# A change to a kernel

A Trainium2 kernel in Tile. Each change is traced through the code before it is run; then its result is given, and at the end why.

## The inputs

From the reference program:

~~~python
D_MODEL = 1024
BATCH = 1
SEQ = 256
DEPTH = 2
HEAD_DIM = 64
N_HEADS = D_MODEL // HEAD_DIM
HEADS_A = (N_HEADS * 3) // 8
HEADS_B = N_HEADS // 4
HEADS_C = N_HEADS - HEADS_A - HEADS_B
D_A = HEADS_A * HEAD_DIM
D_B = HEADS_B * HEAD_DIM
D_C = HEADS_C * HEAD_DIM
D_MIX = D_A + D_B + D_C
D_PROJ = 2 * D_A + 2 * D_B + 3 * D_C
CONV_A_WIDTH = 31
CONV_C_WIDTH = 3
CHUNK = 128
D_FF = 128 * ((8 * D_MODEL // 3 + 127) // 128)
RMS_EPS = 1e-6
LN_EPS = 1e-5
SPLITS = [int(s) for s in np.cumsum([D_A, D_A, D_B, D_B, D_C, D_C, D_C])[:-1]]
kernel_name = "hybrid_conformer_gmlp_shortconv_macaron"
_first_inputs = setup_inputs
_narrow_inputs = setup_inputs
~~~

The reference program's inputs, by name, type and shape:

~~~text
x: float32 [1, 256, 1024]
ffn1_norm: float32 [2, 1024]
ffn1_w_gate: float32 [2, 1024, 2816]
ffn1_w_up: float32 [2, 1024, 2816]
ffn1_w_down: float32 [2, 2816, 1024]
mix_norm: float32 [2, 1024]
w_in: float32 [2, 1024, 2432]
conv_a_w: float32 [2, 31, 384]
conv_a_b: float32 [2, 384]
ln_a_g: float32 [2, 384]
ln_a_b: float32 [2, 384]
ln_v_g: float32 [2, 256]
ln_v_b: float32 [2, 256]
w_s: float32 [2, 4, 128, 128]
b_s: float32 [2, 4, 128]
conv_c_w: float32 [2, 3, 384]
w_out: float32 [2, 1024, 1024]
ffn2_norm: float32 [2, 1024]
ffn2_w_gate: float32 [2, 1024, 2816]
ffn2_w_up: float32 [2, 1024, 2816]
ffn2_w_down: float32 [2, 2816, 1024]
final_norm: float32 [1024]
~~~

## The kernel

This version passes the check below.

~~~python
from contextlib import ExitStack
import concourse.bass as bass
import concourse.tile as tile
from concourse import mybir
from concourse.masks import make_identity
from concourse._compat import with_exitstack
F32 = mybir.dt.float32
F32R = mybir.dt.float32r
I32 = mybir.dt.int32
AF = mybir.ActivationFunctionType
ALU = mybir.AluOpType
PSUM = bass.MemoryType.PSUM
P = 128
L = 2
D = 1024
T = 256
DT = D // P
FF = 2816
FT = FF // P
NA, NB, NC = 3, 2, 3
NIN = 2 * NA + 2 * NB + 3 * NC
HB = 4
CHUNK = 128
NCH = T // CHUNK
WA = 31
WC = 3
RMS_EPS = 1e-6
LN_EPS = 1e-5
RSQRT_SEED = float(0x5F3759DF)
COL = {}
_n = 0
for _name, _w in (
    ("ffn1_norm", DT), ("mix_norm", DT), ("ffn2_norm", DT),
    ("conv_a_w", NA * WA), ("conv_a_b", NA), ("ln_a_g", NA), ("ln_a_b", NA),
    ("ln_v_g", NB), ("ln_v_b", NB), ("conv_c_w", NC * WC),
):
    COL[_name] = _n
    _n += _w
LCOLS = _n
NCOLS = L * LCOLS + DT
A_VAL, A_GATE, B_U, B_V = 0, NA, 2 * NA, 2 * NA + NB
C_B = 2 * NA + 2 * NB
C_C, C_X = C_B + NC, C_B + 2 * NC
IN_ORDER = [t for i in range(NA) for t in (A_GATE + i, A_VAL + i)]
IN_ORDER += [B_V + i for i in range(NB)] + [B_U + i for i in range(NB)]
IN_ORDER += [t for i in range(NC) for t in (C_C + i, C_X + i, C_B + i)]
PAGE_BLOCKS = 8
PAGE = PAGE_BLOCKS * P
PER_LOAD = 2
AHEAD = 8
BACK = 6
@with_exitstack
def hybrid_trunk(ctx, tc, x_t, par, w_st, b_s, wts, out):
    nc = tc.nc
    const = ctx.enter_context(tc.tile_pool(name="const", bufs=1))
    raws = ctx.enter_context(tc.tile_pool(name="raws", bufs=3))
    parts = ctx.enter_context(tc.tile_pool(name="parts", bufs=10))
    acts = ctx.enter_context(tc.tile_pool(name="acts", bufs=1))
    work = ctx.enter_context(tc.tile_pool(name="work", bufs=44))
    tmp = ctx.enter_context(tc.tile_pool(name="tmp", bufs=2))
    ps_mm = ctx.enter_context(tc.tile_pool(name="ps_mm", bufs=6, space=PSUM))
    ps_sm = ctx.enter_context(tc.tile_pool(name="ps_sm", bufs=2, space=PSUM))
    pages = []
    state = {"next": 0, "at": 0}
    n_pages = wts.shape[0] * PER_LOAD
    def load_pages():
        n = state["next"] // PER_LOAD
        raw = raws.tile([P, PER_LOAD, PAGE], F32, tag="raw", name=f"raw{n}")
        src = wts[n].rearrange("p (a c) -> p a c", c=PAGE)
        if n < 2:
            for i in range(PER_LOAD):
                nc.sync.dma_start(raw[:, i, :], src[:, i, :])
        else:
            nc.sync.dma_start(raw, src)
        for i in range(PER_LOAD):
            hi = parts.tile([P, PAGE], F32R, tag="hi", name=f"hi{n}_{i}")
            lo = parts.tile([P, PAGE], F32R, tag="lo", name=f"lo{n}_{i}")
            nc.scalar.copy(hi, raw[:, i, :])
            nc.vector.tensor_sub(lo, raw[:, i, :], hi)
            pages.append((hi, lo))
        state["next"] += PER_LOAD
    def weights(n):
        at = state["at"]
        state["at"] += n
        last = (at + n - 1) // PAGE_BLOCKS
        while state["next"] < min(last + 1 + AHEAD, n_pages):
            load_pages()
        got = []
        for i in range(at, at + n):
            hi, lo = pages[i // PAGE_BLOCKS]
            c = i % PAGE_BLOCKS * P
            got.append((hi[:, c:c + P], lo[:, c:c + P]))
        return got
    def mm(ps, w, act, ks, first, last):
        for k in ks:
            (wh, wl), (xh, xl) = w[k], act[k]
            nc.tensor.matmul(ps, wh, xh, start=k == first, stop=False)
            nc.tensor.matmul(ps, wh, xl, start=False, stop=False)
            nc.tensor.matmul(ps, wl, xh, start=False, stop=k == last)
    x = [acts.tile([P, T], F32, tag=f"x{d}", name=f"x{d}") for d in range(DT)]
    xall = x_t.rearrange("p (d t) -> p d t", t=T)
    par_sb = const.tile([P, NCOLS], F32, name="par_sb")
    nc.scalar.dma_start(par_sb, par)
    for d in range(DT):
        nc.scalar.dma_start(x[d], xall[:, d, :])
    ident = const.tile([P, P], F32, name="ident")
    make_identity(nc, ident)
    ones = const.tile([P, 1], F32, name="ones")
    nc.vector.memset(ones, 1.0)
    ones_sq = const.tile([P, P], F32, name="ones_sq")
    nc.gpsimd.memset(ones_sq, 1.0)
    wst = const.tile([P, L, HB, CHUNK], F32, name="wst")
    bsb = const.tile([P, L, NB, CHUNK], F32, name="bsb")
    apad = [const.tile([P, WA - 1 + T], F32, name=f"apad{i}") for i in range(NA)]
    zpad = [const.tile([P, WC - 1 + T], F32, name=f"zpad{i}") for i in range(NC)]
    for t, n in [(t, WA - 1) for t in apad] + [(t, WC - 1) for t in zpad]:
        nc.gpsimd.memset(t[:, :n], 0.0)
    def load_gating():
        nc.scalar.dma_start(wst, w_st)
        nc.gpsimd.affine_select(
            out=wst, in_=wst, pattern=[[0, L * HB], [1, CHUNK]],
            compare_op=ALU.is_ge, fill=0.0, base=0, channel_multiplier=-1,
        )
        for l in range(L):
            for h in range(HB):
                nc.scalar.dma_start(
                    bsb[(h % 2) * 64:(h % 2) * 64 + 64, l, h // 2, :],
                    b_s[l, h:h + 1, :].broadcast_to([64, CHUNK]),
                )
    def col(l, name, i):
        c = (L * LCOLS if name == "final_norm" else l * LCOLS + COL[name]) + i
        return par_sb[:, c:c + 1]
    def rsqrt_rows(ps, scale, eps, name):
        m = tmp.tile([P, 2], F32, tag="rs_m", name=f"{name}_m")
        nc.vector.tensor_scalar(m, ps, scale, eps, ALU.mult, ALU.add)
        yi = tmp.tile([P, 2], I32, tag="rs_i", name=f"{name}_i")
        nc.vector.tensor_scalar(yi, m.bitcast(I32), -0.5, RSQRT_SEED, ALU.mult, ALU.add)
        y = yi.bitcast(F32)
        for it in range(3):
            a = tmp.tile([P, 2], F32, tag="rs_a", name=f"{name}_a{it}")
            b = tmp.tile([P, 2], F32, tag="rs_b", name=f"{name}_b{it}")
            y2 = tmp.tile([P, 2], F32, tag="rs_y", name=f"{name}_y{it}")
            nc.vector.scalar_tensor_tensor(a, y, -0.5, y, ALU.mult, ALU.mult)
            nc.vector.tensor_mul(b, a, m)
            nc.vector.scalar_tensor_tensor(y2, b, 1.5, y, ALU.add, ALU.mult)
            y = y2
        pb = ps_sm.tile([P, T], F32, tag="sm", name=f"{name}_pb")
        for h in range(2):
            nc.tensor.matmul(
                pb[:, h * P:(h + 1) * P], y[:, h:h + 1].broadcast_to([P, P]), ident,
                start=True, stop=True,
            )
        return pb
    def token_sums(tiles, name):
        ps = ps_sm.tile([P, 2], F32, tag="sm", name=f"{name}_ps")
        for h in range(2):
            for n, t in enumerate(tiles):
                nc.tensor.matmul(
                    ps[:, h:h + 1], t[:, h * P:(h + 1) * P], ones,
                    start=n == 0, stop=n == len(tiles) - 1,
                )
        return ps
    class Norm:
        def __init__(self, l, name):
            self.l, self.name, self.act = l, name, {}
            self.id = f"{name}{l}"
            self.sums = []
        def feed(self, d, split=True):
            if split:
                g = col(self.l, self.name, d)
                xh = acts.tile([P, T], F32R, tag=f"xh{d}", name=f"{self.id}_xh{d}")
                xl = acts.tile([P, T], F32R, tag=f"xl{d}", name=f"{self.id}_xl{d}")
                nc.scalar.activation(xh, x[d], AF.Copy, scale=g)
                nc.vector.scalar_tensor_tensor(xl, x[d], g, xh, ALU.mult, ALU.subtract)
                self.act[d] = (xh, xl)
            tag, bufs = ("sq0", 2) if d == 0 else ("sq", 3)
            sq = tmp.tile([P, T], F32, tag=tag, bufs=bufs, name=f"{self.id}_sq{d}")
            nc.scalar.activation(sq, x[d], AF.Square)
            if d == 0 or d >= DT - 2:
                self.sums.append(sq)
            else:
                nc.vector.tensor_add(self.sums[0], self.sums[0], sq)
        def finish(self, want):
            ps = token_sums(self.sums, self.id)
            pb = rsqrt_rows(ps, 1.0 / D, RMS_EPS, self.id)
            got = []
            for n, (func, scale) in enumerate(want):
                r = tmp.tile([P, T], F32, tag=f"rb{n}", name=f"{self.id}_rb{n}")
                nc.scalar.activation(r, pb, func, scale=scale)
                got.append(r)
            return got
    def split_act(src, name):
        hi = work.tile([P, T], F32R, tag="w", name=f"{name}_h")
        lo = work.tile([P, T], F32R, tag="w", name=f"{name}_l")
        nc.scalar.copy(hi, src)
        nc.vector.tensor_sub(lo, src, hi)
        return hi, lo
    def lead(groups, act, n):
        out_ps = []
        for w, name in groups:
            ps = ps_mm.tile([P, T], F32, tag="mm", name=name)
            mm(ps, w, act, range(n - 1), 0, n - 1)
            out_ps.append(ps)
        for (w, _), ps in zip(groups, out_ps):
            mm(ps, w, act, [n - 1], 0, n - 1)
        return out_ps
    def ffn(l, s, norm, nxt):
        act = norm.act
        rb = rbh = None
        mid = {}
        early = {}
        for f in range(FT):
            nm = f"f{l}{s}_{f}"
            if f == 0:
                gs = []
                for ff in range(2):
                    w = weights(2 * DT)
                    gs += [(w[:DT], f"f{l}{s}_{ff}_pg"), (w[DT:], f"f{l}{s}_{ff}_pu")]
                pss = lead(gs, act, DT)
                early = {0: pss[:2], 1: pss[2:]}
                rb, rbh = norm.finish([(AF.Copy, 1.0), (AF.Copy, 0.5)])
            if f in early:
                pg, pu = early[f]
            else:
                w = weights(2 * DT)
                pg = ps_mm.tile([P, T], F32, tag="mm", name=f"{nm}_pg")
                mm(pg, w[:DT], act, range(DT), 0, DT - 1)
                pu = ps_mm.tile([P, T], F32, tag="mm", name=f"{nm}_pu")
                mm(pu, w[DT:], act, range(DT), 0, DT - 1)
            g = tmp.tile([P, T], F32, tag="g", name=f"{nm}_g")
            nc.vector.tensor_mul(g, pg, rb)
            sg = tmp.tile([P, T], F32, tag="sg", name=f"{nm}_sg")
            nc.scalar.activation(sg, g, AF.Silu)
            m = tmp.tile([P, T], F32, tag="m", name=f"{nm}_m")
            nc.vector.tensor_mul(m, pu, sg)
            mid[f] = split_act(m, nm)
        for d in range(DT):
            w = weights(FT)
            pd = ps_mm.tile([P, T], F32, tag="mm", name=f"f{l}{s}_pd{d}")
            mm(pd, w, mid, range(FT), 0, FT - 1)
            t = tmp.tile([P, T], F32, tag="t", name=f"f{l}{s}_t{d}")
            nc.vector.tensor_mul(t, pd, rbh)
            nc.vector.tensor_add(x[d], t, x[d])
            nxt.feed(d, split=nxt.name != "final_norm")
    def layer_norm(tiles, eps, name):
        n = len(tiles)
        psm = ps_sm.tile([P, T], F32, tag="sm", name=f"{name}_mean")
        for i, t in enumerate(tiles):
            nc.tensor.matmul(psm, ones_sq, t, start=i == 0, stop=i == n - 1)
        xc, sq = [], []
        for i, t in enumerate(tiles):
            c = work.tile([P, T], F32, tag="w", name=f"{name}_c{i}")
            nc.vector.scalar_tensor_tensor(c, psm, -1.0 / (n * P), t, ALU.mult, ALU.add)
            q = work.tile([P, T], F32, tag="w", name=f"{name}_q{i}")
            nc.scalar.activation(q, c, AF.Square)
            xc.append(c)
            sq.append(q)
        ps = token_sums(sq, name)
        return xc, rsqrt_rows(ps, 1.0 / (n * P), eps, name)
    def conv_ops(l, i, ap, c0, c1):
        taps = COL["conv_a_w"] + l * LCOLS + i * WA
        wt = [par_sb[:, taps + j:taps + j + 1] for j in range(WA)]
        yield lambda: nc.vector.tensor_scalar(
            c0, ap[:, 0:T], wt[0], col(l, "conv_a_b", i), ALU.mult, ALU.add)
        yield lambda: nc.vector.tensor_scalar(c1, ap[:, 1:1 + T], wt[1], None, ALU.mult)
        for j in range(2, WA):
            c = (c0, c1)[j % 2]
            yield lambda j=j, c=c: nc.vector.scalar_tensor_tensor(
                c, ap[:, j:j + T], wt[j], c, ALU.mult, ALU.add)
        yield lambda: nc.vector.tensor_add(c0, c0, c1)
    def mixer(l, norm, nxt):
        act = norm.act
        nm = f"m{l}"
        psd = {}
        conv, back = [], []
        def drain(n):
            for _ in range(min(n, len(back))):
                back.pop(0)()
        def proj(j):
            if j in psd:
                return psd.pop(j)
            ps = ps_mm.tile([P, T], F32, tag="mm", name=f"{nm}_p{j}")
            mm(ps, weights(DT), act, range(DT), 0, DT - 1)
            drain(BACK)
            return ps
        js = IN_ORDER[:4]
        gs = [(weights(DT), f"{nm}_p{j}") for j in js]
        psd = dict(zip(js, lead(gs, act, DT)))
        rb, rb2 = norm.finish([(AF.Copy, 1.0), (AF.Square, 1.0)])
        H = WA - 1
        for i in range(NA):
            pg, pv = proj(A_GATE + i), proj(A_VAL + i)
            g = tmp.tile([P, T], F32, tag="g", name=f"{nm}_ag{i}")
            nc.vector.tensor_mul(g, pg, rb)
            sg = tmp.tile([P, T], F32, tag="sg", name=f"{nm}_as{i}")
            nc.scalar.activation(sg, g, AF.Sigmoid)
            t = tmp.tile([P, T], F32, tag="m", name=f"{nm}_at{i}")
            nc.vector.tensor_mul(t, sg, rb)
            ap = apad[i]
            nc.vector.tensor_mul(ap[:, H:], pv, t)
            c0 = work.tile([P, T], F32, tag="w", name=f"{nm}_ac{i}0")
            c1 = work.tile([P, T], F32, tag="w", name=f"{nm}_ac{i}1")
            conv.append(c0)
            back.extend(conv_ops(l, i, ap, c0, c1))
        mix = {}
        vs = []
        for i in range(NB):
            pv = proj(B_V + i)
            g = tmp.tile([P, T], F32, tag="g", name=f"{nm}_bg{i}")
            nc.vector.tensor_mul(g, pv, rb)
            v = work.tile([P, T], F32, tag="w", name=f"{nm}_bv{i}")
            nc.scalar.activation(v, g, AF.Gelu_apprx_tanh)
            vs.append(v)
        us = []
        for i in range(NB):
            pu = proj(B_U + i)
            g = tmp.tile([P, T], F32, tag="g", name=f"{nm}_bh{i}")
            nc.vector.tensor_mul(g, pu, rb)
            u = work.tile([P, T], F32, tag="w", name=f"{nm}_bu{i}")
            nc.scalar.activation(u, g, AF.Gelu_apprx_tanh)
            us.append(u)
        xc, pr = layer_norm(vs, LN_EPS, f"{nm}_lv")
        vn = []
        for i in range(NB):
            y = work.tile([P, T], F32, tag="w", name=f"{nm}_by{i}")
            nc.vector.tensor_mul(y, pr, xc[i])
            v = work.tile([P, T], F32, tag="w", name=f"{nm}_bn{i}")
            nc.scalar.activation(v, y, AF.Identity, scale=col(l, "ln_v_g", i), bias=col(l, "ln_v_b", i))
            vn.append(v)
        vt = []
        for c in range(NCH):
            pt = ps_sm.tile([P, NB * P], F32, tag="sm", name=f"{nm}_pt{c}")
            for i in range(NB):
                nc.tensor.transpose(pt[:, i * P:(i + 1) * P], vn[i][:, c * CHUNK:(c + 1) * CHUNK], ident)
            t = work.tile([P, NB * P], F32, tag="w", name=f"{nm}_vt{c}")
            nc.scalar.copy(t, pt)
            vt.append(t)
        for i in range(NB):
            pz = ps_sm.tile([P, T], F32, tag="sm", name=f"{nm}_pz{i}")
            for c in range(NCH):
                for h in range(2):
                    hd = 2 * i + h
                    nc.tensor.matmul(
                        pz[h * 64:(h + 1) * 64, c * CHUNK:(c + 1) * CHUNK],
                        vt[c][:, hd * 64:(hd + 1) * 64], wst[:, l, hd, :],
                        start=True, stop=True,
                    )
            z = tmp.tile([P, T], F32, tag="t", name=f"{nm}_bz{i}")
            nc.vector.tensor_tensor(
                z.rearrange("p (c t) -> p c t", c=NCH),
                pz.rearrange("p (c t) -> p c t", c=NCH),
                bsb[:, l, i:i + 1, :].broadcast_to([P, NCH, CHUNK]),
                op=ALU.add,
            )
            b = work.tile([P, T], F32, tag="w", name=f"{nm}_bo{i}")
            nc.vector.tensor_mul(b, z, us[i])
            mix[NA + i] = split_act(b, f"{nm}_b{i}")
        HC = WC - 1
        for i in range(NC):
            pc, px = proj(C_C + i), proj(C_X + i)
            c = tmp.tile([P, T], F32, tag="g", name=f"{nm}_cc{i}")
            nc.vector.tensor_mul(c, pc, rb2)
            zp = zpad[i]
            nc.vector.tensor_mul(zp[:, HC:], px, c)
            ac = work.tile([P, T], F32, tag="w", name=f"{nm}_cv{i}")
            taps = COL["conv_c_w"] + l * LCOLS + i * WC
            wt = [par_sb[:, taps + j:taps + j + 1] for j in range(WC)]
            nc.vector.tensor_scalar(ac, zp[:, 0:T], wt[0], None, ALU.mult)
            for j in range(1, WC):
                nc.vector.scalar_tensor_tensor(ac, zp[:, j:j + T], wt[j], ac, ALU.mult, ALU.add)
            r = tmp.tile([P, T], F32, tag="t", name=f"{nm}_cr{i}")
            nc.vector.tensor_mul(r, ac, rb)
            pb = proj(C_B + i)
            o = work.tile([P, T], F32, tag="w", name=f"{nm}_co{i}")
            nc.vector.tensor_mul(o, pb, r)
            mix[NA + NB + i] = split_act(o, f"{nm}_c{i}")
        drain(len(back))
        xc, pr = layer_norm(conv, LN_EPS, f"{nm}_la")
        for i in range(NA):
            y = work.tile([P, T], F32, tag="w", name=f"{nm}_ay{i}")
            nc.vector.tensor_mul(y, pr, xc[i])
            a = work.tile([P, T], F32, tag="w", name=f"{nm}_ao{i}")
            nc.scalar.activation(a, y, AF.Silu, scale=col(l, "ln_a_g", i), bias=col(l, "ln_a_b", i))
            mix[i] = split_act(a, f"{nm}_a{i}")
        ks = list(range(NA, DT)) + list(range(NA))
        n_open = 5
        for d0 in range(0, DT, n_open):
            ds = range(d0, min(d0 + n_open, DT))
            pss, ws = {}, {}
            for part in (ks[:DT - NA], ks[DT - NA:]):
                for d in ds:
                    if d not in pss:
                        pss[d] = ps_mm.tile([P, T], F32, tag="mm", name=f"{nm}_po{d}")
                        ws[d] = weights(DT)
                    mm(pss[d], ws[d], mix, part, ks[0], ks[-1])
            for d in ds:
                nc.vector.tensor_add(x[d], pss[d], x[d])
                nxt.feed(d)
    n1 = Norm(0, "ffn1_norm")
    load_pages()
    for d in range(DT):
        n1.feed(d)
    for l in range(L):
        nm = Norm(l, "mix_norm")
        if l == 0:
            load_gating()
        ffn(l, 0, n1, nm)
        n2 = Norm(l, "ffn2_norm")
        mixer(l, nm, n2)
        n1 = Norm(l + 1, "ffn1_norm") if l + 1 < L else Norm(0, "final_norm")
        ffn(l, 1, n2, n1)
    (rb,) = n1.finish([(AF.Copy, 1.0)])
    ov = out.rearrange("p (d t) -> p d t", t=T)
    for d in range(DT):
        y = work.tile([P, T], F32, tag="w", name=f"y{d}")
        nc.vector.scalar_tensor_tensor(y, x[d], col(0, "final_norm", d), rb, ALU.mult, ALU.mult)
        nc.sync.dma_start(ov[:, d, :], y)
def _channels(a):
    import numpy as np
    a = a.reshape(-1, a.shape[-1] // P, P)
    return np.ascontiguousarray(a.transpose(2, 1, 0)).reshape(P, -1)
def _blocks(w):
    k, n = w.shape
    return w.reshape(k // P, P, n // P, P).transpose(2, 0, 1, 3)
def kernel(**inputs):
    import numpy as np
    import concourse.bacc as bacc
    from concourse.bass_utils import run_bass_kernel_spmd
    a = {k: np.asarray(v) for k, v in inputs.items()}
    x = a["x"][0]
    cols = []
    for l in range(L):
        for name in COL:
            cols.append(_channels(a[name][l]))
    cols.append(_channels(a["final_norm"]))
    stream = []
    for l in range(L):
        for s in (1, 2):
            g, u = _blocks(a[f"ffn{s}_w_gate"][l]), _blocks(a[f"ffn{s}_w_up"][l])
            stream += [np.stack([g, u], axis=1), _blocks(a[f"ffn{s}_w_down"][l])]
            if s == 1:
                stream += [_blocks(a["w_in"][l])[IN_ORDER], _blocks(a["w_out"][l])]
    wts = np.concatenate([b.reshape(-1, P, P) for b in stream])
    per = PER_LOAD * PAGE_BLOCKS
    wts = np.ascontiguousarray(wts.reshape(-1, per, P, P).transpose(0, 2, 1, 3))
    arrays = {
        "x_t": np.ascontiguousarray(x.reshape(T, DT, P).transpose(2, 1, 0)).reshape(P, DT * T),
        "par": np.ascontiguousarray(np.concatenate(cols, axis=1)),
        "w_st": np.ascontiguousarray(a["w_s"].transpose(3, 0, 1, 2)),
        "b_s": np.ascontiguousarray(a["b_s"]),
        "wts": wts.reshape(-1, P, per * P),
    }
    nc = bacc.Bacc("TRN2", target_bir_lowering=False, num_devices=1)
    args = [
        nc.dram_tensor(n, v.shape, mybir.dt.from_np(v.dtype), kind="ExternalInput").ap()
        for n, v in arrays.items()
    ]
    out = nc.dram_tensor("out", (P, DT * T), F32, kind="ExternalOutput").ap()
    with tile.TileContext(nc) as tc:
        hybrid_trunk(tc, *args, out)
    r = run_bass_kernel_spmd(nc, [arrays], core_ids=[0])
    y = np.asarray(r.results[0]["out"]).reshape(P, DT, T)
    return np.ascontiguousarray(y.transpose(2, 1, 0)).reshape(1, T, D)
~~~

## The check

Each version is built for the chip and then run in the instruction-level simulator with its race detector on. The run must end, and the outputs must be finite and agree with the reference within bounds. A version can fail by a data race, a semaphore race, a deadlock, NaN or inf, wrong values, a read of memory that it has not written, or a refusal by the build. The simulator fills memory that was never written with NaN and refuses most reads of bytes that still belong to an earlier tile. Tile gives a tile its slot at its first write; tiles of one tag take their slots in the order in which the code first writes them, while other ready work may be reordered; a deadlock over slots is found when the kernel is built.

## Change 1, to the kernel above

~~~diff
--- before.py
+++ after.py
@@ -46,45 +46,49 @@
 IN_ORDER += [t for i in range(NC) for t in (C_C + i, C_X + i, C_B + i)]
 PAGE_BLOCKS = 8
 PAGE = PAGE_BLOCKS * P
-PER_LOAD = 2
-AHEAD = 8
+RAWS = 4
+PARTS = 15
+AHEAD = 13
+LOAD_AHEAD = 4
+WORK = 30
+HALF = FT // 2
+N_OPEN = 5
 BACK = 6
 @with_exitstack
 def hybrid_trunk(ctx, tc, x_t, par, w_st, b_s, wts, out):
     nc = tc.nc
     const = ctx.enter_context(tc.tile_pool(name="const", bufs=1))
-    raws = ctx.enter_context(tc.tile_pool(name="raws", bufs=3))
-    parts = ctx.enter_context(tc.tile_pool(name="parts", bufs=10))
+    raws = ctx.enter_context(tc.tile_pool(name="raws", bufs=RAWS))
+    parts = ctx.enter_context(tc.tile_pool(name="parts", bufs=PARTS))
     acts = ctx.enter_context(tc.tile_pool(name="acts", bufs=1))
-    work = ctx.enter_context(tc.tile_pool(name="work", bufs=44))
+    work = ctx.enter_context(tc.tile_pool(name="work", bufs=WORK))
     tmp = ctx.enter_context(tc.tile_pool(name="tmp", bufs=2))
     ps_mm = ctx.enter_context(tc.tile_pool(name="ps_mm", bufs=6, space=PSUM))
     ps_sm = ctx.enter_context(tc.tile_pool(name="ps_sm", bufs=2, space=PSUM))
     pages = []
-    state = {"next": 0, "at": 0}
-    n_pages = wts.shape[0] * PER_LOAD
-    def load_pages():
-        n = state["next"] // PER_LOAD
-        raw = raws.tile([P, PER_LOAD, PAGE], F32, tag="raw", name=f"raw{n}")
-        src = wts[n].rearrange("p (a c) -> p a c", c=PAGE)
-        if n < 2:
-            for i in range(PER_LOAD):
-                nc.sync.dma_start(raw[:, i, :], src[:, i, :])
-        else:
-            nc.sync.dma_start(raw, src)
-        for i in range(PER_LOAD):
-            hi = parts.tile([P, PAGE], F32R, tag="hi", name=f"hi{n}_{i}")
-            lo = parts.tile([P, PAGE], F32R, tag="lo", name=f"lo{n}_{i}")
-            nc.scalar.copy(hi, raw[:, i, :])
-            nc.vector.tensor_sub(lo, raw[:, i, :], hi)
+    loaded = []
+    state = {"at": 0}
+    n_pages = wts.shape[0]
+    def load_to(n):
+        while len(loaded) < min(n, n_pages):
+            i = len(loaded)
+            raw = raws.tile([P, PAGE], F32, tag="raw", name=f"raw{i}")
+            nc.sync.dma_start(raw, wts[i])
+            loaded.append(raw)
+    def split_to(n):
+        while len(pages) < min(n, n_pages):
+            i = len(pages)
+            load_to(i + LOAD_AHEAD)
+            hi = parts.tile([P, PAGE], F32R, tag="hi", name=f"hi{i}")
+            lo = parts.tile([P, PAGE], F32R, tag="lo", name=f"lo{i}")
+            nc.scalar.copy(hi, loaded[i])
+            nc.vector.tensor_sub(lo, loaded[i], hi)
             pages.append((hi, lo))
-        state["next"] += PER_LOAD
     def weights(n):
         at = state["at"]
         state["at"] += n
         last = (at + n - 1) // PAGE_BLOCKS
-        while state["next"] < min(last + 1 + AHEAD, n_pages):
-            load_pages()
+        split_to(last + 1 + AHEAD)
         got = []
         for i in range(at, at + n):
             hi, lo = pages[i // PAGE_BLOCKS]
@@ -206,42 +210,43 @@
         return out_ps
     def ffn(l, s, norm, nxt):
         act = norm.act
-        rb = rbh = None
-        mid = {}
         early = {}
-        for f in range(FT):
-            nm = f"f{l}{s}_{f}"
-            if f == 0:
-                gs = []
-                for ff in range(2):
+        gs = []
+        for f in range(2):
+            w = weights(2 * DT)
+            gs += [(w[:DT], f"f{l}{s}_{f}_pg"), (w[DT:], f"f{l}{s}_{f}_pu")]
+        pss = lead(gs, act, DT)
+        early = {0: pss[:2], 1: pss[2:]}
+        rb, rbh = norm.finish([(AF.Copy, 1.0), (AF.Copy, 0.5)])
+        for half in range(2):
+            fs = range(half * HALF, (half + 1) * HALF)
+            mid = []
+            for f in fs:
+                nm = f"f{l}{s}_{f}"
+                if f in early:
+                    pg, pu = early[f]
+                else:
                     w = weights(2 * DT)
-                    gs += [(w[:DT], f"f{l}{s}_{ff}_pg"), (w[DT:], f"f{l}{s}_{ff}_pu")]
-                pss = lead(gs, act, DT)
-                early = {0: pss[:2], 1: pss[2:]}
-                rb, rbh = norm.finish([(AF.Copy, 1.0), (AF.Copy, 0.5)])
-            if f in early:
-                pg, pu = early[f]
-            else:
-                w = weights(2 * DT)
-                pg = ps_mm.tile([P, T], F32, tag="mm", name=f"{nm}_pg")
-                mm(pg, w[:DT], act, range(DT), 0, DT - 1)
-                pu = ps_mm.tile([P, T], F32, tag="mm", name=f"{nm}_pu")
-                mm(pu, w[DT:], act, range(DT), 0, DT - 1)
-            g = tmp.tile([P, T], F32, tag="g", name=f"{nm}_g")
-            nc.vector.tensor_mul(g, pg, rb)
-            sg = tmp.tile([P, T], F32, tag="sg", name=f"{nm}_sg")
-            nc.scalar.activation(sg, g, AF.Silu)
-            m = tmp.tile([P, T], F32, tag="m", name=f"{nm}_m")
-            nc.vector.tensor_mul(m, pu, sg)
-            mid[f] = split_act(m, nm)
-        for d in range(DT):
-            w = weights(FT)
-            pd = ps_mm.tile([P, T], F32, tag="mm", name=f"f{l}{s}_pd{d}")
-            mm(pd, w, mid, range(FT), 0, FT - 1)
-            t = tmp.tile([P, T], F32, tag="t", name=f"f{l}{s}_t{d}")
-            nc.vector.tensor_mul(t, pd, rbh)
-            nc.vector.tensor_add(x[d], t, x[d])
-            nxt.feed(d, split=nxt.name != "final_norm")
+                    pg = ps_mm.tile([P, T], F32, tag="mm", name=f"{nm}_pg")
+                    mm(pg, w[:DT], act, range(DT), 0, DT - 1)
+                    pu = ps_mm.tile([P, T], F32, tag="mm", name=f"{nm}_pu")
+                    mm(pu, w[DT:], act, range(DT), 0, DT - 1)
+                g = tmp.tile([P, T], F32, tag="g", name=f"{nm}_g")
+                nc.vector.tensor_mul(g, pg, rb)
+                sg = tmp.tile([P, T], F32, tag="sg", name=f"{nm}_sg")
+                nc.scalar.activation(sg, g, AF.Silu)
+                m = tmp.tile([P, T], F32, tag="m", name=f"{nm}_m")
+                nc.vector.tensor_mul(m, pu, sg)
+                mid.append(split_act(m, nm))
+            for d in range(DT):
+                w = weights(HALF)
+                pd = ps_mm.tile([P, T], F32, tag="mm", name=f"f{l}{s}_pd{d}_{half}")
+                mm(pd, w, mid, range(HALF), 0, HALF - 1)
+                t = tmp.tile([P, T], F32, tag="t", name=f"f{l}{s}_t{d}_{half}")
+                nc.vector.tensor_mul(t, pd, rbh)
+                nc.vector.tensor_add(x[d], t, x[d])
+                if half:
+                    nxt.feed(d, split=nxt.name != "final_norm")
     def layer_norm(tiles, eps, name):
         n = len(tiles)
         psm = ps_sm.tile([P, T], F32, tag="sm", name=f"{name}_mean")
@@ -260,9 +265,8 @@
     def conv_ops(l, i, ap, c0, c1):
         taps = COL["conv_a_w"] + l * LCOLS + i * WA
         wt = [par_sb[:, taps + j:taps + j + 1] for j in range(WA)]
-        yield lambda: nc.vector.tensor_scalar(
-            c0, ap[:, 0:T], wt[0], col(l, "conv_a_b", i), ALU.mult, ALU.add)
-        yield lambda: nc.vector.tensor_scalar(c1, ap[:, 1:1 + T], wt[1], None, ALU.mult)
+        nc.scalar.activation(c0, ap[:, 0:T], AF.Identity, scale=wt[0], bias=col(l, "conv_a_b", i))
+        nc.scalar.activation(c1, ap[:, 1:1 + T], AF.Copy, scale=wt[1])
         for j in range(2, WA):
             c = (c0, c1)[j % 2]
             yield lambda j=j, c=c: nc.vector.scalar_tensor_tensor(
@@ -383,7 +387,7 @@
             nc.scalar.activation(a, y, AF.Silu, scale=col(l, "ln_a_g", i), bias=col(l, "ln_a_b", i))
             mix[i] = split_act(a, f"{nm}_a{i}")
         ks = list(range(NA, DT)) + list(range(NA))
-        n_open = 5
+        n_open = N_OPEN
         for d0 in range(0, DT, n_open):
             ds = range(d0, min(d0 + n_open, DT))
             pss, ws = {}, {}
@@ -397,7 +401,7 @@
                 nc.vector.tensor_add(x[d], pss[d], x[d])
                 nxt.feed(d)
     n1 = Norm(0, "ffn1_norm")
-    load_pages()
+    split_to(2)
     for d in range(DT):
         n1.feed(d)
     for l in range(L):
@@ -437,11 +441,13 @@
     for l in range(L):
         for s in (1, 2):
             g, u = _blocks(a[f"ffn{s}_w_gate"][l]), _blocks(a[f"ffn{s}_w_up"][l])
-            stream += [np.stack([g, u], axis=1), _blocks(a[f"ffn{s}_w_down"][l])]
+            gu, dn = np.stack([g, u], axis=1), _blocks(a[f"ffn{s}_w_down"][l])
+            for half in (slice(0, HALF), slice(HALF, FT)):
+                stream += [gu[half], dn[:, half]]
             if s == 1:
                 stream += [_blocks(a["w_in"][l])[IN_ORDER], _blocks(a["w_out"][l])]
     wts = np.concatenate([b.reshape(-1, P, P) for b in stream])
-    per = PER_LOAD * PAGE_BLOCKS
+    per = PAGE_BLOCKS
     wts = np.ascontiguousarray(wts.reshape(-1, per, P, P).transpose(0, 2, 1, 3))
     arrays = {
         "x_t": np.ascontiguousarray(x.reshape(T, DT, P).transpose(2, 1, 0)).reshape(P, DT * T),
@@ -450,7 +456,7 @@
         "b_s": np.ascontiguousarray(a["b_s"]),
         "wts": wts.reshape(-1, P, per * P),
     }
-    nc = bacc.Bacc("TRN2", target_bir_lowering=False, num_devices=1)
+    nc = bacc.Bacc("TRN2", target_bir_lowering=False, num_devices=1, dynamic_dma_scratch_size=1024)
     args = [
         nc.dram_tensor(n, v.shape, mybir.dt.from_np(v.dtype), kind="ExternalInput").ap()
         for n, v in arrays.items()
~~~

### Trace

**1. The hunks, in order.**
- Constants: `RAWS = 4`, `PARTS = 15`, `AHEAD = 13`, `LOAD_AHEAD = 4`, `WORK = 30`, `HALF = 11`.
- Pools: `raw` 4 slots of [128,1024] F32; `hi` and `lo` 15 slots each; `w` 30 slots.
- `load_to`/`split_to`: one page per DMA; `weights` calls `split_to(last + 1 + AHEAD)`.
- `ffn`: two halves; `mid` is a list of 11; `pd` (tag `mm`) sums 11 blocks; `x[d]` is updated twice; `feed` only in half 1.
- `conv_ops`: first writes of `c0`, `c1` move to ScalarE and are no longer yielded.
- `n_open = N_OPEN`, still 5. `split_to(2)` at the start.
- Host: stream cut by halves, `per = 8`, `dynamic_dma_scratch_size=1024`.

**2. Does the stream match the calls to `weights`?** `gu` is [22,2,8,P,P] and `dn` is [8,22,P,P]. One half is `gu[half]`, 176 blocks (22 pages), then `dn[:, half]`, 88 blocks (11 pages).
- Half 0: two `weights(16)` before the loop (f=0,1), nine in it (f=2..10): 176 blocks. Then 8 × `weights(11)` = 88.
- Half 1: f=11..21 are not in `early`, 11 × 16 = 176, then 88.
- For `pd`, `w[k]` is down block `half*11+k` of output d, and `mid[k]` is f = `half*11+k`. They pair.
- d=0 takes blocks 0..10 (pages 0,1 of that part), d=5 takes 55..65 (pages 6,7,8), d=7 takes 77..87 (pages 9,10).

A layer has 66+19+8+66 = 159 pages, so `n_pages` = 318, and both loops are capped by `min(n, n_pages)`. `load_to(i + LOAD_AHEAD)` fills `loaded` to index i+3, or to 317 at the end, so `loaded[i]` always exists. Layout and indices agree.

**3. Does the update of `x[d]` after half 0 spoil half 1?** Half 1's matmuls read `act`, the tiles `xh{d}`/`xl{d}`, not `x`. `rb` and `rbh` come from the `sq` tiles written in the earlier `feed`. `nc.vector.tensor_add(x[d], t, x[d])` adds `pd*rbh` twice, and the scale is linear, so the sum equals the old one up to rounding. `if half:` holds `nxt.feed` back until `x[d]` is complete. The new `xh{d}` needs the single slot of the old one, whose last reader is the f=21 matmul, which needs nothing from `feed`. Each `pd` is a new PSUM tile opened by `start=k == first` with first = 0, so no stale sum is added. The values hold.

**4. Can `hi`/`lo` slots deadlock?** The first `weights(16)` has last = 1 and splits pages up to 14: 15 slots, full. The second has last = 3 and traces pages 15 and 16, which need pages 0 and 1 released. Their readers are the `lead` matmuls, traced later. Those need pages 0..3, `act` and four of six `mm` slots, none of which depends on page 15. The copy `nc.scalar.copy(hi, loaded[i])` for page 15 is merely not ready, and other ready work passes it.

The widest holder is the output projection: five pages p..p+4 stay live until the second `part`, while splits are traced up to p+17. The second part needs `mix[0..2]`, which are tag `w` tiles built from projections on earlier pages. Five live pages are below 15, so the ordered first writes advance.

For `raw`: raw i+4 waits for raw i's release, which follows the split of page i, which waits only for a part slot. The chain points backwards and has no cycle.

**5. Are 30 `w` slots enough?** In `ffn` each `pd` needs all 11 pairs: 22 live. Half 1's first four pairs fill the other 8; the fifth waits for half 0's `mid`, released after `pd7_0`, which is earlier in tag `mm` order than `pg` of f=11 and needs no further `w` tile.

Mixer, counting tiles that must be live together, with slots taken from the free pool:
- `c0`, `c1` × 3: 6.
- Branch B: `vs` 2, `us` 2, `xc` 2, `q` 2 gives 14; later `y`, `vn`, `vt` replace released tiles.
- Branch C: 6 + four B splits + six C splits + `ac`, `o`: at most 18.
- Last norm: 10 splits + 3 `c0` + 3 `xc` + 3 `q` = 19; then 16 splits plus `xc`, `y`, `a`, under 22.

`c0` of i=0 outlives 38 later allocations, which matters only for a ring, and a free pool reuses the short-lived slots. The peak of 22 fits.

**6. The new ScalarE writes.** `back.extend(conv_ops(...))` runs the generator at once, so both activations are traced directly after `nc.vector.tensor_mul(ap[:, H:], pv, t)`. They read `ap[:, 0:256]` and `ap[:, 1:257]`; columns 0..29 are written by `nc.gpsimd.memset(t[:, :n], 0.0)`, columns 30..285 by that multiply. The Trainium skill, "ScalarE: Activation LUTs", states that the engine computes func(scale·in + bias) with scale and bias allowed as per-partition pointers, which gives `ap*wt[0]+bias` and `ap*wt[1]`; all operands are F32 in SBUF. The deferred taps j=2..30 read `c0`/`c1` after these full writes, and Tile's access tracking supplies the ScalarE-to-VectorE wait. `drain(len(back))` still empties the list, now 30 ops per i, before `layer_norm(conv, ...)`. In layer 1 the write of `ap` follows all layer-0 readers, ScalarE's included, by the same tracking.

**7. SBUF per partition, in bytes.**
- raws 4 × 4096 = 16384; parts 30 × 4096 = 122880; work 30720; acts 24 × 1024 = 24576.
- tmp: `sq0` 2, `sq` 3, `rb0`, `rb1`, `g`, `sg`, `m`, `t` 2 each: 17 × 1024 = 17408; ten `rs_*` slots at 32 = 320.
- const: `LCOLS` = 139, `NCOLS` = 286, so `par_sb` 1152; `ident` 512; `ones` 32; `ones_sq` 512; `wst` 4096; `bsb` 2048; `apad` 3 × 1152; `zpad` 3 × 1056: 14976.

The total is 227264. The Trainium skill, "SBUF — State Buffer", gives 224 KiB active, 229376, less the descriptor scratch. With the scratch at 1024 these figures leave 228352, so 1088 bytes remain before any further reserve. This takes padding as 32 bytes per partition; at 128 the total would be 228608, over by 256. The allocator's lines and any further reserve are not printed.

**8. Does the small scratch hurt a DMA?** The Trainium skill, "DMA: Bandwidth & Descriptors", places the SBUF descriptor rings on the GpSimd path only. Every `dma_start` here is on `nc.sync` or `nc.scalar`, so none writes to that area.

**9. Weighing.** No index, slot or ordering fault follows from the printed lines. The riskiest new access is the ScalarE read of `apad`, closed by the halo memset and the multiply traced just before it. The largest remaining risk is a refusal for space, with about 1 KiB of margin; next is a slot deadlock, which steps 4 and 5 do not find. The forecast is a pass.

Verdict before the run: it passes the check (chance of passing: 77 in 100).

### Result

The version passed the check.

## Why change 1 passed

A near version was refused by the build:

~~~text
ValueError: only gpsimd can initiate dmas that cast (dtypes that differ, or float32r to float32r), but attempted to cast in_=AP(tensor=DRamTensorHandle(name='wts', shape=VecI64([159, 128, 2048]), dtype=dt.float32r, base_partition=0, manual_sbuf_range=None, manual_base_name=None, donated_from=None), offset=0, ap=[[2048, 128], [1, 1024]], const_val=None, runtime_checks=(), dep_tracking_offset=None) to out=AP(tensor=Tile(name='raw0_120', shape=VecI64([128, 2, 1024]), dtype=dt.float32r, base_partition=0, manual_sbuf_range=None, manual_base_name=None, donated_from=None), offset=0, ap=[[2048, 128], [1, 1024]], const_val=None, runtime_checks=(), dep_tracking_offset=None)
[cut]
~~~

From that version to this one (the hunks that bear on the fault; 3 others are left out):

~~~diff
--- before.py
+++ after.py
@@ -69,25 +68,20 @@
     pages = []
     loaded = []
-    state = {"split": 0, "at": 0}
-    n_pages = wts.shape[0] * PER_LOAD
+    state = {"at": 0}
+    n_pages = wts.shape[0]
     def load_to(n):
-        while len(loaded) * PER_LOAD < min(n, n_pages):
+        while len(loaded) < min(n, n_pages):
             i = len(loaded)
-            raw = raws.tile([P, PER_LOAD, PAGE], F32R, tag="raw", name=f"raw{i}")
-            src = wts[i].bitcast(F32R).rearrange("p (a c) -> p a c", c=PAGE)
-            if i < 2:
-                for j in range(PER_LOAD):
-                    nc.sync.dma_start(raw[:, j, :], src[:, j, :])
-            else:
-                nc.sync.dma_start(raw, src)
+            raw = raws.tile([P, PAGE], F32, tag="raw", name=f"raw{i}")
+            nc.sync.dma_start(raw, wts[i])
             loaded.append(raw)
     def split_to(n):
         while len(pages) < min(n, n_pages):
             i = len(pages)
-            load_to(i + 1 + LOAD_AHEAD)
-            lo = loaded[i // PER_LOAD][:, i % PER_LOAD, :]
+            load_to(i + LOAD_AHEAD)
             hi = parts.tile([P, PAGE], F32R, tag="hi", name=f"hi{i}")
-            nc.scalar.copy(hi, lo.bitcast(F32))
-            nc.vector.tensor_sub(lo, lo.bitcast(F32), hi)
+            lo = parts.tile([P, PAGE], F32R, tag="lo", name=f"lo{i}")
+            nc.scalar.copy(hi, loaded[i])
+            nc.vector.tensor_sub(lo, loaded[i], hi)
             pages.append((hi, lo))
     def weights(n):
~~~

The weakest place is the rewritten page loader, where each weight page must reach SBUF and end as an F32R pair. Two lines keep it legal: `raw = raws.tile([P, PAGE], F32, tag="raw", ...)` and `nc.sync.dma_start(raw, wts[i])`. Source and destination are both float32, so the copy is plain. The F32R tiles are written by engines only: `nc.scalar.copy(hi, loaded[i])` and `nc.vector.tensor_sub(lo, loaded[i], hi)`.

The near version tried to use the landing tile as `lo` itself. It declared `raw` as F32R, read `wts[i].bitcast(F32R)`, and still issued the transfer on `nc.sync`. The message names that pair, `wts` and `raw0_120`, both `dt.float32r`, and states the rule: only gpsimd can initiate DMAs that cast, float32r to float32r included. By that rule a float32r destination always casts, from a float32 source because the dtypes differ and from a float32r source because the message names that case. The build refused at the first load, offset 0, so the rest of that version is not run.

The price of the separate `lo` tag is space: `hi` and `lo` take 2 × 15 × 4096 = 122880 bytes per partition, and the build accepted that with `RAWS = 4`, `WORK = 30` and the scratch at 1024. A run on a chip: not run.

The trace in hindsight. Steps 2, 4, 5 and 7 decided it: stream order, slots and space. Step 7's figure for the larger padding holds on a recount: "at 128 the total would be 228608, over by 256". The ten `rs_*` slots add 960, `ones` adds 96 and three `zpad` add 288, giving 227264 + 1344 = 228608, which stands. Step 7 rested on unprinted allocator lines and a guessed padding; steps 4 and 5 on the scheduler passing unready work. The result settles both doubts: the kernel fits and the build found no slot deadlock. The trace never checked the dtype pair of the rewritten `dma_start`, the point on which the near version failed.

To carry over. When a change alters the dtype of a tile that a DMA writes, or bitcasts the DMA's source, check the dtype pair against the issuing queue: a float32r destination counts as a cast and may be issued only from GpSimd, not from `nc.sync` or `nc.scalar`.
